# A change to a kernel

A Trainium2 kernel in raw Bass. Each change is traced through the code before it is run; then its result is given, and at the end why.

## The inputs

From the reference program:

~~~python
D_MODEL = 1024
BATCH = 1
SEQ = 512
DEPTH = 2
HEAD_DIM = 64
ATTN_HEADS = 8
ATTN_KV_HEADS = 2
ATTN_GROUP = ATTN_HEADS // ATTN_KV_HEADS
WINDOW = 128
ATTN_BLOCK = 128
ROPE_THETA = 10000.0
RET_HEADS = 4
RET_DK = 64
RET_DV = 64
RET_CHUNK = 128
GLA_HEADS = 4
GLA_DK = 32
GLA_DV = 64
GLA_CHUNK = 64
GLA_GATE_RANK = 16
GLA_GATE_NORMALIZER = 16.0
EPS = 1e-6
ATTN_W = ATTN_HEADS * HEAD_DIM
RET_W = RET_HEADS * RET_DV
GLA_W = GLA_HEADS * GLA_DV
D_MIX = ATTN_W + RET_W + GLA_W
IN_SIZES = (
    ATTN_HEADS * HEAD_DIM, ATTN_KV_HEADS * HEAD_DIM, ATTN_KV_HEADS * HEAD_DIM, ATTN_W,
    RET_HEADS * RET_DK, RET_HEADS * RET_DK, RET_HEADS * RET_DV, RET_W,
    GLA_HEADS * GLA_DK, GLA_HEADS * GLA_DK, GLA_HEADS * GLA_DV, GLA_W,
    GLA_GATE_RANK,
)
D_IN = sum(IN_SIZES)
IN_SPLITS = [int(s) for s in np.cumsum(IN_SIZES)[:-1]]
GRID_W = 64
CTX_LEN = 256
Q_BLOCK = 128
NEG_INF = -1e30
A_Q_HEADS = 8
A_KV_HEADS = 2
A_GROUP = A_Q_HEADS // A_KV_HEADS
B_HEADS = 8
def setup_inputs(seed=0):
    out = dict(first_inputs(seed))
    for name, value in second_inputs(seed + 1).items():
        if name != "x":
            out[name + "_2"] = value
    return out
def setup_inputs(seed=0):
    import zlib
    import numpy as np
    out = dict(_drawn_inputs(seed))
    spreads = {}
    factors = {'b_mod': 2.86,
     'pre_norm_gain': 3.553,
     'post_norm_gain': 6.371,
     'attn_sinks': 8.0,
     'gla_gate_b': 8.0,
     'gla_norm_gain': 8.0,
     'ev_sink_2': 8.0,
     'ev_q_norm_2': 6.237,
     'od_qk_norm_2': 8.0,
     'od_lambda_2': 8.0,
     'od_subln_2': 2.746}
    for name, (base, spread) in spreads.items():
        noise = np.random.default_rng([zlib.crc32(name.encode()), seed]).standard_normal(out[name].shape)
        drawn = base * np.exp(spread * noise) if base else spread * noise
        out[name] = __import__('jax').numpy.asarray(drawn.astype(out[name].dtype))
    for name, factor in factors.items():
        out[name] = (out[name] * factor).astype(out[name].dtype)
    return out
~~~

## The kernel

This version passes the check below. Parts that the changes do not touch are left out, as marked.

~~~python
from contextlib import ExitStack
import math
import numpy as np
import concourse.bass as bass
from concourse import mybir
F32 = mybir.dt.float32
F32R = mybir.dt.float32r
BF16 = mybir.dt.bfloat16
I32 = mybir.dt.int32
U32 = mybir.dt.uint32
ALU = mybir.AluOpType
ACT = mybir.ActivationFunctionType
AX = mybir.AxisListType.X
P = 128
D = 1024
KT = D // P
S = 512
CTX = 256
XT = S // P
CT = CTX // P
TOK = S + CTX
DEPTH = 2
EPS = 1e-6
NEG = -1e30
HALF = 512
# ... lines 26 to 36 left out
    at, cols = 0, {}
# ... lines 38 to 41 left out
STATIC_COLS, STATIC_W = _layout([("ident", P), ("ones", P)])
# ... lines 43 to 57 left out
    src, dst = np.arange(P)[:, None], np.arange(P)[None, :]
# ... lines 59 to 65 left out
    part = np.arange(P)[:, None] // 64
# ... lines 67 to 84 left out
        half = width // 4
# ... lines 86 to 91 left out
        for name, parts in (("cos", cos), ("sin", sin)):
# ... lines 93 to 96 left out
    def __init__(self, sem):
        self.sem, self.planned = sem, 0
    def plan(self, n):
        before = self.planned
        self.planned += n
        return before
class Steps:
    def __init__(self, eng, sem):
        self.eng, self.sem, self.n = eng, sem, 0
    def mark(self, ins):
        self.n += 1
        ins.then_inc(self.sem, 1)
        return self.n
    def chain(self, ins):
        self.eng.wait_ge(self.sem, self.mark(ins))
def build(nc, a, out):
    with ExitStack() as ctx:
        base = (nc.sbuf_base + 31) // 32 * 32
        room = nc.sbuf_usable_end - base
        place = [0]
        def at(name, shape, dt, offset):
            assert offset + int(np.prod(shape[1:])) * mybir.dt.size(dt) <= room, (name, offset)
            return nc.alloc_sbuf_tensor_at(name, shape, dt, offset=base + offset)
        def static(name, shape, dt=F32):
            t = at(name, shape, dt, place[0])
            place[0] += (int(np.prod(shape[1:])) * mybir.dt.size(dt) + 31) // 32 * 32
            return t
        def region(start):
            where = [start]
            def take(name, shape, dt=F32):
                t = at(name, shape, dt, where[0])
                where[0] += (int(np.prod(shape[1:])) * mybir.dt.size(dt) + 31) // 32 * 32
                return t
            take.where = where
            return take
        def signal(name):
            return Signal(ctx.enter_context(nc.semaphore(name)))
        ps = ctx.enter_context(nc.psum_tensor("ps", [P, 8, HALF], F32))
        X = static("x_tokens", [P, XT + CT, D])
        ht_at = place[0]
        HT = static("h_transposed", [P, 2, KT, TOK], F32R)
# ... lines 138 to 141 left out
        aux_at = place[0]
# ... lines 143 to 145 left out
        gate_rows = static("gate_rows", [P, 4, D])
        mod_cols = static("mod_columns", [P, 8, KT, 2])
        c_raw = static("c_raw", [P, 3, KT])
# ... lines 149 to 155 stand in the diff
        identb = static("ident_bf16", [P, P], BF16)
        window = static("window_bf16", [P, 2 * P], BF16)
        small_at, SMALL = place[0], 5696
        arena = small_at + SMALL
        ident = con[:, slice(*STATIC_COLS["ident"])]
        ones = con[:, slice(*STATIC_COLS["ones"])]
# ... lines 162 to 174 stand in the diff
        w_hi_ready, w_lo_ready, w_used = signal("w_hi_ready"), signal("w_lo_ready"), signal("w_used")
        phase_done = signal("phase_done")
        out_landed = signal("out_landed")
        dve_step, act_step, pool_step = signal("dve_step"), signal("act_step"), signal("pool_step")
        units_done = {"act": 0, "pool": 0, "pe": 0}
        phases_done = {"pe": 0, "act": 0, "dve": 0, "pool": 0}
        def phase_end(eng, name):
            phases_done[name] += 1
# ... lines 183 to 189 stand in the diff
        stream = []
        ring = {"weight": [], "mod": []}
        def ring_slot(sp, kind):
            u = len(stream)
            if u >= 4:
                before, n = stream[u - 4]
                sp.wait_ge((w_lo_ready if before == "weight" else mod_unit).sem, n + 1)
# ... lines 197 to 203 left out
        def weights_high(act, k, n):
            i = units_done["act"]
            units_done["act"] += 1
            u = ring["weight"][i]
            act.wait_ge(w_landed[u % 4].sem, 16 * (u // 4 + 1))
            if i >= 2:
                act.wait_ge(w_used.sem, i - 1)
            act.activation(w_hi[:, i % 2, 0:k * n], w_raw[:, u % 4, 0:k * n], ACT.Copy).then_inc(w_hi_ready.sem, 1)
        def weights_low(pool, k, n):
            i = units_done["pool"]
            units_done["pool"] += 1
            u = ring["weight"][i]
            pool.wait_ge(w_hi_ready.sem, i + 1)
            pool.tensor_tensor(w_lo[:, i % 2, 0:k * n], w_raw[:, u % 4, 0:k * n],
                               w_hi[:, i % 2, 0:k * n].bitcast(F32), ALU.subtract).then_inc(w_lo_ready.sem, 1)
# ... lines 219 to 228 left out
        mod_unit, mod_summed, mod_turned, mod_kept = (signal(n) for n in ("mod_unit", "mod_summed", "mod_turned", "mod_kept"))
        mod_ready = signal("mod_bias_cleared")
        turns_before = []
        class ModJob:
# ... lines 233 to 288 left out
            def turn(self, pe):
                pe.wait_ge(mod_summed.sem, self.k + 1)
                for r in range(self.turns):
                    m = self.turn0 + r
                    if m >= 2:
                        pe.wait_ge(mod_kept.sem, m - 1)
# ... lines 295 to 302 left out
            def keep(self, act):
# ... lines 304 to 315 stand in the diff
                    for n, kind, gain, targets in vectors for half in range(2)]
        class Modulation:
            def __init__(self, jobs, other_loads):
                self.jobs, self.other_loads = jobs, other_loads
# ... lines 320 to 333 left out
            def scalar(self, act):
                for job in self.jobs:
# ... lines 336 to 421 stand in the diff
                    weights_high(act, 2, HALF)
# ... lines 423 to 431 left out
        class MixTransposed:
# ... lines 433 to 463 left out
            def vector(self, dve):
                for g, (kt, tiles) in enumerate(self.groups):
# ... lines 466 to 471 left out
                    ins.then_inc(ht_low.sem, 1)
# ... lines 473 to 476 left out
        acc_ready, acc_free = signal("acc_ready"), signal("acc_free")
        class Linear:
            def __init__(self, w, chunks, dst, mods=()):
                self.w, self.chunks, self.dst = w, chunks, dst
                self.mods = list(mods) + [[]] * (len(chunks) - len(mods))
                self.a0 = acc_ready.plan(sum(len(t) - 1 for _, _, t in chunks))
                self.f0 = acc_free.plan(sum(len(t) for _, _, t in chunks))
# ... lines 484 to 494 stand in the diff
                            jobs[0].load(sp, q)
# ... lines 496 to 498 left out
            def scalar(self, act):
                before = []
                for c, ((c0, n, tiles), jobs) in enumerate(zip(self.chunks, self.mods)):
                    steps = self.beside["act"].get(c, [])
                    for q in range(4):
                        if c or q >= 2:
# ... lines 505 to 510 stand in the diff
                    before = jobs
                for job in before:
                    job.keep(act)
# ... lines 514 to 523 stand in the diff
                    for q in range(4):
# ... lines 525 to 528 left out
            def tensor(self, pe):
                first = 0
                for (c0, n, tiles), jobs in zip(self.chunks, self.mods):
                    for q in range(4):
# ... lines 533 to 539 stand in the diff
                                kt = 2 * q + j
                                if first == 0 and i == 0:
                                    wait_features(pe, self.source, kt)
                                ins = matmul3(pe, ps[:, i % 6, 0:n], [HT[:, s, kt, t * P:(t + 1) * P] for s in range(2)],
                                              [w[s][:, j, :] for s in range(2)], start=(kt == 0), stop=(kt == KT - 1))
                            if q == 3 and t != tiles[-1]:
                                ins.then_inc(acc_ready.sem, 1)
                        ins.then_inc(w_used.sem, 1)
# ... lines 548 to 550 left out
                    first += len(tiles)
# ... lines 552 to 597 stand in the diff
                pass
# ... lines 599 to 602 left out
        class Attention:
            TURN_BANK, SUM_BANK = 7, 6
# ... lines 605 to 649 left out
            def wait(self, eng, s, count):
                if count > 0:
                    eng.wait_ge(s.sem, self.b[s] + count)
# ... lines 653 to 814 left out
                    ins = dve.tensor_scalar(x["dst"], sums, self.st[:, 5, r:r + 1], None, ALU.mult)
                elif x["kind"] == "gated":
                    self.wait(dve, s_norm, 2 * s + 2)
                    ins = dve.tensor_tensor(x["dst"], sums, x["other"], ALU.mult)
                else:
                    ins = dve.tensor_copy(x["dst"], sums)
# ... lines 821 to 873 left out
            def square(self, act, s):
                o = self.order[s]
                self.wait(act, s_out, s + 1)
                self.wait(act, s_squared, o)
                act.activation(self.squares[3], self.steps[s]["dst"], ACT.Square, accum_out=self.squares[0][:, o:o + 1]).then_inc(s_squared.sem, 1)
# ... lines 879 to 895 left out
        def turn(srcs):
            return [("turn", s.shape[1], i * P, s) for i, s in enumerate(srcs)]
        class Pieces:
            def __init__(self, groups, pool=None):
                self.groups, self.pool = groups, pool
                self.t0 = made.plan(len(groups))
                self.kept = []
                free = 0
                for g in groups:
                    if "mask" in g or free % 2:
                        s = kept_v
                    else:
                        s = kept_a
                    free += "mask" not in g
                    self.kept.append((s, s.plan(1) + 1))
# ... lines 911 to 942 left out
                            ins = eng.tensor_scalar(dst, src, group["scale"], None, ALU.mult)
# ... lines 944 to 956 left out
            def __init__(self, act=None, dve=None, pool=None, sp=None):
                none = lambda eng: None
                self.scalar, self.vector, self.gpsimd, self.sync = act or none, dve or none, pool or none, sp or none
# ... lines 960 to 962 left out
        f_out, f_added = signal("ffn_out_ready"), signal("ffn_out_added")
# ... lines 964 to 970 stand in the diff
                self.w_in, self.w_out, self.T = w_in, w_out, tiles
# ... lines 972 to 980 left out
                for p, part in enumerate(self.parts):
# ... lines 982 to 984 left out
                    for h in range(2):
                        u += len(part)
                        self.out_unit[p, h] = self.w0 + u
# ... lines 988 to 993 stand in the diff
                for p, part in enumerate(self.parts):
# ... lines 995 to 1017 left out
            def scalar(self, act):
                n, before = self.T * P, None
                w, k = self.segs[0][1], len(self.segs)
                for p, part in enumerate(self.parts):
                    for g in part:
# ... lines 1023 to 1029 left out
                        act.wait_ge(w_used.sem, self.gate_unit[g])
# ... lines 1031 to 1035 left out
                    for i in range(2 * len(part)):
                        weights_high(act, 2, HALF)
                        if i == 1:
                            self.split_hidden(act, before, True)
                            before = None
# ... lines 1041 to 1049 stand in the diff
                    for g in part:
                        if g:
# ... lines 1052 to 1057 left out
                        before = g
                    for i in range(2 * len(part)):
                        weights_low(pool, 2, HALF)
                        if i == 1:
# ... lines 1062 to 1068 stand in the diff
                    for g in part:
                        for _ in range(3 if len(part) == 3 else 4):
                            if units:
                                job, q = units.pop(0)
                                job.sum(dve, q)
                        self.wait(dve, f_silu, g + 1)
                        dve.wait_ge(w_used.sem, self.up_unit[g])
                        self.wait(dve, f_low, 2 * g)
                        for a in range(2):
                            view = lambda z: z[:, a, 0:n].rearrange("p (s w) -> p s w", w=w)
# ... lines 1079 to 1086 stand in the diff
                            else:
                                dve.wait_ge(w_used.sem, self.out_unit[p, h])
                            if p == 0:
                                ins = dve.tensor_copy(y, ps[:, t, :])
                            else:
# ... lines 1092 to 1097 stand in the diff
                    for g in part:
                        for what, free in ((0, f_silu), (4, f_full)):
                            for half in range(2):
                                w = weights_use(pe, 4, GROUP)
                                if half == 0:
                                    self.wait(pe, free, g if free is f_silu else 2 * g)
                                    if what and p and g == part[0] and self.mods[p - 1]:
                                        job = self.mods[p - 1][-1]
                                        pe.wait_ge(mod_kept.sem, job.turn0 + job.turns)
                                for a in range(2):
                                    for s, (c0, n) in enumerate(self.segs):
                                        bank = what + a * k + s
                                        if half == 0 and p and g == part[0] and bank < self.T:
                                            self.wait(pe, f_added, i - self.T + bank + 1)
# ... lines 1112 to 1147 left out
        take = region(arena)
# ... lines 1149 to 1154 left out
        turns = at("turns", [P, XT, 2, 64], F32, take.where[0] - 2 * XT * 2 * 64 * 4 - 640 * 4)
        angle = at("angle", [P, XT, 2, 64], F32, aux_at)
        take = region(aux_at)
# ... lines 1158 to 1187 left out
        take = region(ht_at)
# ... lines 1189 to 1197 left out
        take = region(ht_at)
# ... lines 1199 to 1207 left out
        take = region(levels_at)
# ... lines 1209 to 1214 left out
        schedule = []
# ... lines 1216 to 1223 left out
            def sp(eng):
                for dst, src in early:
                    eng.dma_start(dst, src, allow_slow_non_contiguous=True).then_inc(early_landed.sem, 16)
# ... lines 1227 to 1289 left out
            def sp(eng):
                if l:
                    sp_waits_phase(eng, barrier)
                for dst, src in small_loads:
                    eng.dma_start(dst, src, allow_slow_non_contiguous=True).then_inc(load_in.sem, 16)
# ... lines 1295 to 1313 left out
                def step(eng):
                    eng.wait_ge(sines_ready.sem, 3)
                    linear.wait_copied(eng, chunk)
                    for t in range(XT):
                        x = P1[:, t, c0:c1]
                        dve_s.chain(rotate(eng, dve_s, x, x, cos1[:, t, which], sin1[:, t, which], (c1 - c0) // 64, 1, 32, rope_tmp_one))
                return step
            def silu_columns(c0, n, chunk, t):
                def step(eng):
                    linear.wait_copied(eng, chunk)
                    x = P1[:, t, c0:c0 + n]
                    eng.activation(x, x, ACT.Silu)
# ... lines 1326 to 1476 left out
            def __init__(self):
                n = len(LEVELS)
                self.b = {s: s.plan(n) for s in (g_sub, g_ref, g_fac, g_ql, g_kl)}
                self.b[g_mm], self.b[g_cp] = g_mm.plan(n + 1), g_cp.plan(n + 1)
            def wait(self, eng, s, n):
                if n > 0:
                    eng.wait_ge(s.sem, self.b[s] + n)
# ... lines 1484 to 1545 left out
        take = region(arena)
# ... lines 1547 to 1552 left out
        take = region(ht_at)
        rope_p2 = at("rope_tmp_pool_two", [P, 64], F32, EV_END)
        latent_junk = at("latent_squares", [P, 384], F32, EV_END + 4 * 64)
        take = region(ht_at)
# ... lines 1557 to 1560 left out
        take = region(ht_at)
# ... lines 1562 to 1567 left out
        take = region(arena)
        PO = take("proj_odd", [P, XT + CT, OD_IN])
        rope_tmp_odd = take("rope_tmp_odd", [P, 640])
        take = region(ht_at)
# ... lines 1572 to 1602 left out
            def sp(eng):
                sp_waits_phase(eng, barrier)
                for dst, src in small_loads:
                    eng.dma_start(dst, src, allow_slow_non_contiguous=True).then_inc(load_in.sem, 16)
# ... lines 1607 to 1748 left out
        def layer_odd():
            g = lambda i: a["norm_g_2"][1, i]
            small_loads = [
                (con2[:, :], a["two"]),
                (qk_gain[:, :, :], a["od_qk_norm_2"][0].partition_broadcast(P)),
# ... lines 1754 to 1765 stand in the diff
                                   lambda t, c0, n: PO[:, t, c0:c0 + n], [[job] for job in jobs]))
            linear = schedule[-1]
            parts = [(t, 0, 10) if t < XT else (t, 8, 10) for t in allt]
            m0, r0 = ms_ready.plan(1), rstd_ready.plan(4)
            def lambda_sums(eng):
                eng.wait_ge(load_in.sem, loaded)
# ... lines 1772 to 1774 left out
                eng.tensor_reduce(lam_sum[:, :], lam_prod[:, :, :], AX, ALU.add).then_inc(lambda_summed.sem, 1)
# ... lines 1776 to 1790 left out
                def step(eng):
                    c = slice(15 * i, 15 * i + 15)
                    eng.wait_ge(ms_ready.sem, m0 + 1)
                    eng.tensor_tensor(headr[:, c], headms[:, c], half64[:, c], ALU.pow).then_inc(rstd_ready.sem, 1)
# ... lines 1795 to 1808 left out
            def rotate_diff(c0, chunk):
                def step(eng):
                    linear.wait_copied(eng, chunk)
                    for t in xt:
# ... lines 1813 to 1818 stand in the diff
            groups = []
# ... lines 1820 to 1855 left out
        schedule.append(Work(act=lambda eng: eng.wait_ge(x_landed.sem, 16 * XT)))
# ... lines 1857 to 1920 left out
~~~

## The check

Each version is built for the chip and then run in the instruction-level simulator with its race detector on. The run must end, and the outputs must be finite and agree with the reference within bounds. A version can fail by a data race, a semaphore race, a deadlock, NaN or inf, wrong values, a read of memory that it has not written, or a refusal by the build. The simulator fills memory that was never written with NaN and refuses most reads of bytes that still belong to an earlier tile.

## Change 1, to the kernel above

~~~diff
--- before.py
+++ after.py
@@ -149,7 +149,7 @@
         c_act = static("c_act", [P, 2, KT, 2])
         mod_bias = static("mod_bias", [P, 2, HALF])
         mod_gain = static("mod_gain", [P, HALF])
-        sumsq = static("sumsq", [P, 2, 8])
+        sumsq = static("sumsq", [P, 3, 8])
         meansq = static("meansq", [P, 2, 8])
         rstd = static("rstd", [P, 32])
         minus_half = static("minus_half", [P, 32])
@@ -162,13 +162,17 @@
         mod_acc_aux = at("mod_acc_aux", [P, 2, 2, HALF], F32, aux_at + 2 * D * 2)
         mod_acc_gates = at("mod_acc_gates", [P, 2, 2, HALF], F32, gate_rows_at)
         take = region(arena)
-        xn = take("x_normed", [P, XT + CT, D])
-        junk = take("square_junk", [P, D])
-        h_full = take("h_full", [P, 2, HALF])
+        take("y_room", [P, XT + CT, D])
+        square_junk = take("square_junk", [P, D])
+        h_full = take("h_full", [P, 4, HALF])
+        row_scales = take("row_scales", [P, XT + CT, P])
+        y_junk = take("y_square_junk", [P, HALF])
+        ffn_y_junk = at("ffn_y_square_junk", [P, HALF], F32, aux_at)
+        ffn_square_junk = at("ffn_square_junk", [P, D], F32, aux_at + D * 4)
+        ffn_row_scales = at("ffn_row_scales", [P, XT + CT, P], F32, aux_at + 2 * D * 4)
         take = region(arena)
         Y = take("y_tokens", [P, XT + CT, D])
         act_t = take("ffn_hidden", [P, 2, 6, TOK], F32R)
-        res_junk = at("residual_junk", [P, D], F32, arena + (XT + CT) * D * 4)
         dve_s = act_s = pool_s = None
         load_in = signal("inputs_landed")
         w_landed = [signal(f"w_landed{i}") for i in range(4)]
@@ -183,7 +187,9 @@
             eng.drain().then_inc(phase_done.sem, 1)
             eng.wait_ge(phase_done.sem, 4 * phases_done[name])
         def flows(phase):
-            return isinstance(phase, (NormTransposed, MixTransposed)) or isinstance(phase, FirstWeights) or (isinstance(phase, Residual) and not phase.last)
+            if isinstance(phase, (Linear, FeedForward)):
+                return phase.residual is not None
+            return isinstance(phase, (NormTransposed, MixTransposed, FirstWeights)) or (isinstance(phase, Residual) and not phase.last)
         def sp_waits_phase(sp, n):
             assert not (n and flows(schedule[n - 1]))
             sp.wait_ge(phase_done.sem, 4 * sum(not flows(p) for p in schedule[:n]))
@@ -304,12 +310,14 @@
                 for r in range(self.turns):
                     m = self.turn0 + r
                     act.wait_ge(mod_turned.sem, m + 1)
+                    root = 1.0 if self.kind == "shift" else D ** 0.5
                     if self.kind == "gate":
-                        ins = act.activation(gate_rows[:, self.targets[r], self.half * HALF:(self.half + 1) * HALF], ps[:, 6 + m % 2, :], ACT.Copy)
+                        ins = act.activation(gate_rows[:, self.targets[r], self.half * HALF:(self.half + 1) * HALF], ps[:, 6 + m % 2, :],
+                                             ACT.Copy, scale=root)
                     else:
                         n = len(self.conds)
                         ins = act.activation(mod_cols[:, self.targets[0], 4 * self.half:4 * self.half + 4, 0:n].rearrange("p j r -> p r j"),
-                                             ps[:, 6 + m % 2, 0:4 * n].rearrange("p (r j) -> p r j", j=4), ACT.Copy)
+                                             ps[:, 6 + m % 2, 0:4 * n].rearrange("p (r j) -> p r j", j=4), ACT.Copy, scale=root)
                     ins.then_inc(mod_kept.sem, 1)
         def mod_jobs(w, bias, vectors, conds, acc):
             return [ModJob(w, bias, kind, gain, conds, targets, half, n * D + half * HALF, acc)
@@ -336,86 +344,130 @@
                     job.keep(act)
             def gpsimd(self, pool):
                 pass
-        sq_ready, ms_ready, rstd_ready, xn_ready = (signal(n) for n in ("squares_ready", "meansq_ready", "rstd_ready", "xn_ready"))
+        sq_ready, ms_ready, rstd_ready, scales_ready = (signal(n) for n in ("squares_ready", "meansq_ready", "rstd_ready", "row_scales_ready"))
         ht_turned, ht_high, ht_full, ht_low = (signal(n) for n in ("ht_turned", "ht_high", "ht_full", "ht_low"))
+        ht_turned_ctx = signal("ht_turned_ctx")
         def wait_features(pe, source, kt):
             pe.wait_ge(ht_low.sem, source.g0 + (kt + 1) * len(source.groups) // KT)
         def wait_bank(pe, source, bank):
             if bank in source.bank_done:
                 pe.wait_ge(source.bank_signal.sem, source.bank_done[bank])
-        x_added = signal("x_added")
-        def row_rstd(pool, which, t, squares):
-            pool.wait_ge(sq_ready.sem, squares)
-            ms = meansq[:, which, t:t + 1]
-            pool_s.chain(pool.tensor_scalar(ms, sumsq[:, which, t:t + 1], 1.0 / D, EPS, ALU.mult, ALU.add))
-            pool.tensor_tensor(rstd[:, 8 * which + t:8 * which + t + 1], ms, minus_half[:, 0:1], ALU.pow).then_inc(rstd_ready.sem, 1)
+        x_added, y_squared, y_rstd = signal("x_added"), signal("y_squared"), signal("y_rstd_ready")
         class NormTransposed:
-            def __init__(self, with_ctx, shift, scale, prime, sp=None):
-                self.prime, self.sp = prime, sp
-                self.before = schedule[-1]
-                self.added = self.before.x0 if isinstance(self.before, Residual) else None
+            def __init__(self, with_ctx, shift, scale, prime):
+                self.prime = prime
+                self.host, self.added, self.ahead = None, None, []
                 self.T = XT + (CT if with_ctx else 0)
+                self.order = list(range(self.T))
+                if isinstance(schedule[-1], Residual):
+                    before = schedule[-1]
+                    before.norm, self.host, self.added = self, before.host, before
+                    self.ahead = list(range(before.T, self.T))
+                    self.order = self.ahead + list(range(before.T))
+                ffn = isinstance(self.host, FeedForward)
+                self.junk, self.diag = (ffn_square_junk, ffn_row_scales) if ffn else (square_junk, row_scales)
+                self.place = {t: i for i, t in enumerate(self.order)}
                 self.shift, self.scale = shift, scale
                 self.q0, self.r0 = sq_ready.plan(self.T), rstd_ready.plan(self.T)
-                self.x0 = xn_ready.plan(self.T)
+                self.x0 = scales_ready.plan(self.T)
                 kinds = [(0, range(0, XT)), (1, range(XT, XT + CT))][:1 + with_ctx]
                 self.groups = [(kt, r, tiles) for kt in range(KT) for r, tiles in kinds]
-                self.t0 = ht_turned.plan(len(self.groups))
+                self.t0, self.tc0 = ht_turned.plan(KT), ht_turned_ctx.plan(KT * with_ctx)
                 self.g0 = ht_low.plan(len(self.groups))
                 self.h0 = ht_high.plan(len(self.groups))
                 self.f0 = ht_full.plan(len(self.groups))
-                self.bank_signal = ht_full
-                self.bank_done = {b: self.f0 + len(self.groups) - 8 + b + 1 for b in range(8)}
+                if with_ctx:
+                    x_banks, ctx_banks = [4, 5, 7, 0, 2, 3, 4, 5], [6, 6, 1, 1, 6, 6, 7, 7]
+                    self.spot = {(kt, 0): (x_banks[kt], 0) for kt in range(KT)}
+                    self.spot.update({(kt, 1): (ctx_banks[kt], kt % 2 * CT * P) for kt in range(KT)})
+                else:
+                    self.spot = {(kt, 0): (kt, 0) for kt in range(KT)}
+                self.bank_signal, self.bank_done = ht_full, {}
+                for g, (kt, r, tiles) in enumerate(self.groups):
+                    self.bank_done[self.spot[kt, r][0]] = self.f0 + g + 1
+            def square(self, act, t):
+                if self.added is not None and t not in self.ahead:
+                    act.wait_ge(x_added.sem, self.added.x0 + t + 1)
+                i = self.place[t]
+                if i:
+                    act.wait_ge(sq_ready.sem, self.q0 + i)
+                act.activation(self.junk[:, :], X[:, t, :], ACT.Square, accum_out=sumsq[:, 2, t:t + 1]).then_inc(sq_ready.sem, 1)
+            def factor(self, pool, t):
+                pool.wait_ge(sq_ready.sem, self.q0 + self.place[t] + 1)
+                ms = meansq[:, 1, t:t + 1]
+                pool_s.chain(pool.tensor_scalar(ms, sumsq[:, 2, t:t + 1], D * EPS, None, ALU.add))
+                pool.tensor_tensor(rstd[:, 8 + t:9 + t], ms, minus_half[:, 0:1], ALU.pow).then_inc(rstd_ready.sem, 1)
+            def diagonal(self, act, t):
+                act.wait_ge(rstd_ready.sem, self.r0 + self.place[t] + 1)
+                act.activation(self.diag[:, t, :], ident, ACT.Copy, scale=rstd[:, 8 + t:9 + t]).then_inc(scales_ready.sem, 1)
             def scalar(self, act):
-                for _ in range(2):
-                    weights_high(act, *self.prime)
-                for step in range(self.T + 1):
-                    t = step
-                    if t < self.T:
-                        if self.added is not None and t < self.before.T:
-                            act.wait_ge(x_added.sem, self.added + t + 1)
-                        act.wait_ge(sq_ready.sem, self.q0 + t)
-                        act.activation(junk[:, :], X[:, t, :], ACT.Square, accum_out=sumsq[:, 1, t:t + 1]).then_inc(sq_ready.sem, 1)
-                    t = step - 1
-                    if t >= 0:
-                        act.wait_ge(rstd_ready.sem, self.r0 + t + 1)
-                        act.activation(xn[:, t, :], X[:, t, :], ACT.Copy, scale=rstd[:, 8 + t:9 + t]).then_inc(xn_ready.sem, 1)
+                if self.added is None:
+                    for step in range(self.T + 1):
+                        if step < self.T:
+                            self.square(act, step)
+                        if step == self.T:
+                            weights_high(act, *self.prime)
+                        if step:
+                            self.diagonal(act, step - 1)
+                weights_high(act, *self.prime)
                 for g, (kt, r, tiles) in enumerate(self.groups):
                     n = len(tiles) * P
                     act.wait_ge(ht_full.sem, self.f0 + g + 1)
-                    act.activation(HT[:, 0, kt, tiles[0] * P:tiles[0] * P + n], h_full[:, g % 2, 0:n], ACT.Copy).then_inc(ht_high.sem, 1)
+                    act.activation(HT[:, 0, kt, tiles[0] * P:tiles[0] * P + n], h_full[:, g % 4, 0:n], ACT.Copy).then_inc(ht_high.sem, 1)
             def vector(self, dve):
                 for g, (kt, r, tiles) in enumerate(self.groups):
                     n = len(tiles) * P
-                    dve.wait_ge(ht_turned.sem, self.t0 + g + 1)
-                    if g >= 2:
-                        dve.wait_ge(ht_low.sem, self.g0 + g - 1)
-                    dve.tensor_scalar(h_full[:, g % 2, 0:n], ps[:, g % 8, 0:n], mod_cols[:, self.scale, kt, r:r + 1],
+                    bank, c0 = self.spot[kt, r]
+                    if r:
+                        dve.wait_ge(ht_turned_ctx.sem, self.tc0 + kt // 2 * 2 + 2)
+                    else:
+                        dve.wait_ge(ht_turned.sem, self.t0 + kt + 1)
+                    if g >= 4:
+                        dve.wait_ge(ht_low.sem, self.g0 + g - 3)
+                    dve.tensor_scalar(h_full[:, g % 4, 0:n], ps[:, bank, c0:c0 + n], mod_cols[:, self.scale, kt, r:r + 1],
                                       mod_cols[:, self.shift, kt, r:r + 1], ALU.mult, ALU.add).then_inc(ht_full.sem, 1)
             def gpsimd(self, pool):
-                weights_low(pool, *self.prime)
-                for t in range(self.T):
-                    row_rstd(pool, 1, t, self.q0 + t + 1)
+                if self.added is None:
+                    for t in range(self.T):
+                        self.factor(pool, t)
                 weights_low(pool, *self.prime)
                 for g, (kt, r, tiles) in enumerate(self.groups):
+                    if g == 2 * len(self.groups) // KT:
+                        weights_low(pool, *self.prime)
                     n = len(tiles) * P
                     hi = HT[:, 0, kt, tiles[0] * P:tiles[0] * P + n]
                     pool.wait_ge(ht_full.sem, self.f0 + g + 1)
                     pool.wait_ge(ht_high.sem, self.h0 + g + 1)
-                    pool.tensor_tensor(HT[:, 1, kt, tiles[0] * P:tiles[0] * P + n], h_full[:, g % 2, 0:n], hi.bitcast(F32),
+                    pool.tensor_tensor(HT[:, 1, kt, tiles[0] * P:tiles[0] * P + n], h_full[:, g % 4, 0:n], hi.bitcast(F32),
                                        ALU.subtract).then_inc(ht_low.sem, 1)
+            def turn(self, pe, t, kts, first, last):
+                pe.wait_ge(scales_ready.sem, self.x0 + self.place[t] + 1)
+                r = int(t >= XT)
+                for kt in kts:
+                    bank, c0 = self.spot[kt, r]
+                    if first:
+                        first(bank)
+                    col = c0 + (t - (XT if r else 0)) * P
+                    ins = pe.matmul(ps[:, bank, col:col + P], X[:, t, kt * P:(kt + 1) * P], self.diag[:, t, :], start=True, stop=True)
+                    if last:
+                        ins.then_inc((ht_turned_ctx if r else ht_turned).sem, 1)
             def tensor(self, pe):
-                for g, (kt, r, tiles) in enumerate(self.groups):
-                    if g >= 8:
-                        pe.wait_ge(ht_full.sem, self.f0 + g - 7)
-                    for i, t in enumerate(tiles):
-                        if kt == 0:
-                            pe.wait_ge(xn_ready.sem, self.x0 + t + 1)
-                        ins = pe.transpose(ps[:, g % 8, i * P:(i + 1) * P], xn[:, t, kt * P:(kt + 1) * P], ident)
-                    ins.then_inc(ht_turned.sem, 1)
+                free = lambda bank: self.host.bank_free(pe, bank) if self.host is not None else None
+                xt, ct = list(range(XT)), list(range(XT, self.T))
+                if not ct:
+                    for t in xt:
+                        self.turn(pe, t, range(KT), free if t == 0 else None, t == xt[-1])
+                    return
+                for tiles, kts in sorted(((xt, range(6)), (ct, range(4))), key=lambda z: self.place[z[0][0]]):
+                    for t in tiles:
+                        self.turn(pe, t, kts, free if t == tiles[0] else None, t == tiles[-1])
+                full = lambda kt, r: pe.wait_ge(ht_full.sem, self.f0 + 2 * kt + r + 1)
+                for tiles, kts, read in ((xt, (6,), [(0, 0)]), (xt, (7,), [(1, 0)]), (ct, (4, 5), [(0, 1), (1, 1)]), (ct, (6, 7), [(2, 0)])):
+                    full(*read[-1])
+                    for t in tiles:
+                        self.turn(pe, t, kts, None, t == tiles[-1])
             def sync(self, sp):
-                if self.sp:
-                    self.sp(sp)
+                pass
         class FirstWeights:
             def scalar(self, act):
                 for _ in range(2):
@@ -484,11 +536,27 @@
                 self.w0 = w_used.plan(4 * len(chunks))
                 self.residual = None
                 self.source = schedule[-1]
-                self.beside = {"dve": {}, "act": {}, "pool": {}}
+                self.beside = {"dve": {}, "act": {}, "pool": {}, "sp": {}}
+            def wait_sums(self, eng, c, i):
+                if i < len(self.chunks[c][2]) - 1:
+                    eng.wait_ge(acc_ready.sem, self.a0 + sum(len(t) - 1 for _, _, t in self.chunks[:c]) + i + 1)
+                else:
+                    eng.wait_ge(w_used.sem, self.w0 + 4 * (c + 1))
+            def bank_free(self, pe, bank):
+                n = sum(len(t) for _, _, t in self.chunks)
+                if bank < 6:
+                    i = max(i for i in range(n) if i % 6 == bank) if bank < n else None
+                    if i is not None:
+                        pe.wait_ge(y_squared.sem, self.residual.y0 + i + 1)
+                elif any(self.mods):
+                    job = [job for jobs in self.mods for job in jobs][-1]
+                    pe.wait_ge(mod_kept.sem, job.turn0 + job.turns)
             def wait_copied(self, eng, c):
                 eng.wait_ge(acc_free.sem, self.f0 + sum(len(t) for _, _, t in self.chunks[:c + 1]))
             def sync(self, sp):
-                for (c0, n, tiles), jobs in zip(self.chunks, self.mods):
+                for c, ((c0, n, tiles), jobs) in enumerate(zip(self.chunks, self.mods)):
+                    for step in self.beside["sp"].get(c, []):
+                        step(sp)
                     for q in range(4):
                         weights_load(sp, self.w[q * 256:(q + 1) * 256, c0:c0 + n], 2, n)
                         if len(jobs) == 1:
@@ -505,6 +573,10 @@
                             weights_high(act, 2, n)
                         if q < len(steps):
                             steps[q](act)
+                        if q == 0 and c and self.residual:
+                            for t in tiles:
+                                act.wait_ge(acc_free.sem, self.f0 + t + 1)
+                                self.residual.square(act, 0, t, ps[:, t % 6, 0:n])
                         if q == 1:
                             for job in before:
                                 job.keep(act)
@@ -514,10 +586,10 @@
                 for step in self.beside["act"].get(len(self.chunks), []):
                     step(act)
                 if self.residual:
-                    T = self.residual.T
-                    for t in range(T):
-                        act.wait_ge(acc_free.sem, self.f0 + T + t + 1)
-                        self.residual.square(act, t, res_junk[:, :])
+                    def sums(t):
+                        act.wait_ge(acc_free.sem, self.f0 + self.residual.T + t + 1)
+                        return ps[:, (self.residual.T + t) % 6, :]
+                    self.residual.scalar_tail(act, sums)
             def gpsimd(self, pool):
                 for c, (c0, n, tiles) in enumerate(self.chunks):
                     steps = self.beside["pool"].get(c, [])
@@ -533,7 +605,10 @@
                         w = weights_use(pe, 2, n)
                         for i, t in enumerate(tiles, first):
                             if q == 0 and i >= 6:
-                                pe.wait_ge(acc_free.sem, self.f0 + i - 5)
+                                if self.residual:
+                                    pe.wait_ge(y_squared.sem, self.residual.y0 + i - 5)
+                                else:
+                                    pe.wait_ge(acc_free.sem, self.f0 + i - 5)
                             elif q == 0:
                                 wait_bank(pe, self.source, i)
                             for j in range(2):
@@ -552,46 +627,89 @@
                     for job in jobs:
                         job.turn(pe)
             def vector(self, dve):
-                i = ready = 0
+                i = 0
                 for c, ((c0, n, tiles), jobs) in enumerate(zip(self.chunks, self.mods)):
                     for job in jobs:
                         for q in range(4):
                             job.sum(dve, q)
                     for step in self.beside["dve"].get(c, []):
                         step(dve)
-                    for t in tiles:
-                        if t != tiles[-1]:
-                            ready += 1
-                            dve.wait_ge(acc_ready.sem, self.a0 + ready)
+                    if self.residual:
+                        def gated(t, c=c, c0=c0, n=n):
+                            self.wait_sums(dve, c, t)
+                            gate = gate_rows[:, self.residual.gates[t], c0:c0 + n]
+                            dve.tensor_tensor(self.dst(t, c0, n), ps[:, (c * self.residual.T + t) % 6, 0:n], gate, ALU.mult).then_inc(acc_free.sem, 1)
+                        if c:
+                            self.residual.vector_tail(dve, gated)
                         else:
-                            dve.wait_ge(w_used.sem, self.w0 + 4 * (c + 1))
+                            for t in tiles:
+                                gated(t)
+                        continue
+                    for j, t in enumerate(tiles):
+                        self.wait_sums(dve, c, j)
                         dve.tensor_copy(self.dst(t, c0, n), ps[:, i % 6, 0:n]).then_inc(acc_free.sem, 1)
                         i += 1
-        y_gated = signal("y_gated")
         class Residual:
             def __init__(self, gates, last=False):
-                self.gates, self.T, self.last = gates, len(gates), last
-                self.q0, self.r0, self.x0 = sq_ready.plan(self.T), rstd_ready.plan(self.T), x_added.plan(self.T)
-                self.y0 = y_gated.plan(self.T)
-                schedule[-1].residual = self
-            def square(self, act, t, junk):
-                if t:
-                    act.wait_ge(sq_ready.sem, self.q0 + t)
-                act.activation(junk, Y[:, t, :], ACT.Square, accum_out=sumsq[:, 0, t:t + 1]).then_inc(sq_ready.sem, 1)
+                self.gates, self.T, self.last, self.norm = gates, len(gates), last, None
+                self.host = schedule[-1]
+                self.host.residual = self
+                self.junk = ffn_y_junk if isinstance(self.host, FeedForward) else y_junk
+                self.y0, self.x0 = y_squared.plan(2 * self.T), x_added.plan(self.T)
+                self.r0 = y_rstd.plan(self.T)
+            def square(self, act, half, t, src):
+                i = half * self.T + t
+                if i:
+                    act.wait_ge(y_squared.sem, self.y0 + i)
+                act.activation(self.junk[:, :], src, ACT.Square, accum_out=sumsq[:, half, t:t + 1]).then_inc(y_squared.sem, 1)
+            def factor(self, pool, t):
+                pool.wait_ge(y_squared.sem, self.y0 + self.T + t + 1)
+                ms = meansq[:, 0, t:t + 1]
+                pool_s.chain(pool.tensor_scalar(ms, sumsq[:, 0, t:t + 1], sumsq[:, 1, t:t + 1], D * EPS, ALU.add, ALU.add))
+                pool.tensor_tensor(rstd[:, t:t + 1], ms, minus_half[:, 0:1], ALU.pow).then_inc(y_rstd.sem, 1)
+            def add(self, dve, t):
+                dve.wait_ge(y_rstd.sem, self.r0 + t + 1)
+                dve.scalar_tensor_tensor(out=X[:, t, :], in0=Y[:, t, :], scalar=rstd[:, t:t + 1], in1=X[:, t, :],
+                                         op0=ALU.mult, op1=ALU.add).then_inc(x_added.sem, 1)
+            def vector_tail(self, dve, second_half, gate=None):
+                gated = []
+                for step in range(self.T + 2):
+                    if step < self.T:
+                        second_half(step)
+                    if gate and 0 <= step - 1 < self.T:
+                        gated.append(dve_s.mark(gate(step - 1)))
+                    t = step - (2 if gate else 1)
+                    if 0 <= t < self.T:
+                        if gate:
+                            dve.wait_ge(dve_step.sem, gated[t])
+                        self.add(dve, t)
+            def scalar_tail(self, act, second_half):
+                norm = self.norm
+                for t in norm.ahead if norm else []:
+                    norm.square(act, t)
+                for step in range(self.T + 2):
+                    if step < self.T:
+                        self.square(act, 1, step, second_half(step))
+                    if norm and step == 0:
+                        for t in norm.ahead:
+                            norm.diagonal(act, t)
+                    if norm and step == self.T:
+                        weights_high(act, *norm.prime)
+                    if norm and 0 <= step - 1 < self.T:
+                        norm.square(act, step - 1)
+                    if norm and step >= 2:
+                        norm.diagonal(act, step - 2)
             def gpsimd(self, pool):
-                for t in range(self.T):
-                    row_rstd(pool, 0, t, self.q0 + t + 1)
+                norm = self.norm
+                for t in norm.ahead if norm else []:
+                    norm.factor(pool, t)
+                for step in range(self.T + 1):
+                    if step < self.T:
+                        self.factor(pool, step)
+                    if norm and step:
+                        norm.factor(pool, step - 1)
             def vector(self, dve):
-                for step in range(self.T + 1):
-                    t = step
-                    if t < self.T:
-                        dve.tensor_tensor(Y[:, t, :], Y[:, t, :], gate_rows[:, self.gates[t], :], ALU.mult).then_inc(y_gated.sem, 1)
-                    t = step - 1
-                    if t >= 0:
-                        dve.wait_ge(y_gated.sem, self.y0 + t + 1)
-                        dve.wait_ge(rstd_ready.sem, self.r0 + t + 1)
-                        dve.scalar_tensor_tensor(out=X[:, t, :], in0=Y[:, t, :], scalar=rstd[:, t:t + 1], in1=X[:, t, :],
-                                                 op0=ALU.mult, op1=ALU.add).then_inc(x_added.sem, 1)
+                pass
             def tensor(self, pe):
                 pass
             def scalar(self, act):
@@ -964,7 +1082,6 @@
         GROUP = 256
         GROUPS = FFN // GROUP
         silu_t = at("ffn_silu", [P, 2, TOK], F32, aux_at)
-        ffn_junk = at("ffn_square_junk", [P, D], F32, aux_at + D * 4)
         full_t = at("ffn_full", [P, 2, TOK], F32, aux_at + 2 * TOK * 4)
         class FeedForward:
             def __init__(self, w_in, w_out, tiles, mods=((), (), (), ())):
@@ -988,6 +1105,12 @@
             def wait(self, eng, s, n):
                 if n > 0:
                     eng.wait_ge(s.sem, self.b[s] + n)
+            def bank_free(self, pe, bank):
+                if bank < self.T:
+                    self.wait(pe, f_added, (2 * len(self.parts) - 1) * self.T + bank + 1)
+                elif self.mods[-1]:
+                    job = self.mods[-1][-1]
+                    pe.wait_ge(mod_kept.sem, job.turn0 + job.turns)
             def mod_units(self, p):
                 return [(job, q) for job in self.mods[p] for q in range(4)]
             def sync(self, sp):
@@ -1041,9 +1164,14 @@
                         if i == len(part) + 1:
                             for job in self.mods[p]:
                                 job.keep(act)
+                last = (2 * len(self.parts) - 2) * self.T
                 for t in range(self.T):
-                    self.wait(act, f_added, (2 * len(self.parts) - 1) * self.T + t + 1)
-                    self.residual.square(act, t, ffn_junk[:, :])
+                    self.wait(act, f_added, last + t + 1)
+                    self.residual.square(act, 0, t, Y[:, t, 0:HALF])
+                def sums(t):
+                    self.wait(act, f_added, last + self.T + t + 1)
+                    return Y[:, t, HALF:D]
+                self.residual.scalar_tail(act, sums)
             def gpsimd(self, pool):
                 before = None
                 for part in self.parts:
@@ -1062,7 +1190,7 @@
                             self.split_hidden(pool, before, False)
                             before = None
             def vector(self, dve):
-                w, k, i = self.segs[0][1], len(self.segs), 0
+                w, k = self.segs[0][1], len(self.segs)
                 n = self.T * P
                 for p, part in enumerate(self.parts):
                     units = self.mod_units(p)
@@ -1079,8 +1207,8 @@
                             dve.tensor_tensor(view(full_t), ps[:, 4 + a * k:4 + (a + 1) * k, 0:w], view(silu_t), ALU.mult)\
                                .then_inc(f_full.sem, 1)
                     for h in range(2):
-                        for t in range(self.T):
-                            i += 1
+                        def add(t, p=p, h=h):
+                            i = (2 * p + h) * self.T + t + 1
                             y = Y[:, t, h * HALF:(h + 1) * HALF]
                             if t < self.T - 1:
                                 self.wait(dve, f_out, i - (2 * p + h))
@@ -1092,6 +1220,18 @@
                                 self.wait(dve, f_added, i - 2 * self.T)
                                 ins = dve.tensor_tensor(y, y, ps[:, t, :], ALU.add)
                             ins.then_inc(f_added.sem, 1)
+                        def gate(t, h=h):
+                            z = slice(h * HALF, (h + 1) * HALF)
+                            dve.wait_ge(y_squared.sem, self.residual.y0 + h * self.T + t + 1)
+                            return dve.tensor_tensor(Y[:, t, z], Y[:, t, z], gate_rows[:, self.residual.gates[t], z], ALU.mult)
+                        if part is self.parts[-1] and h:
+                            self.residual.vector_tail(dve, add, gate)
+                            continue
+                        for t in range(self.T):
+                            add(t)
+                        if part is self.parts[-1]:
+                            for t in range(self.T):
+                                gate(t)
             def tensor(self, pe):
                 k, i = len(self.segs), 0
                 for p, part in enumerate(self.parts):
@@ -1754,12 +1894,12 @@
                 (lam_in[:, :, :], a["od_lambda_2"][0].partition_broadcast(P)),
                 (sub_gain[:, :], a["od_subln_2"][0].rearrange("(p o) -> p o", o=1)),
             ]
-            barrier, loaded = len(schedule) - 1, load_in.plan(16 * len(small_loads)) + 16 * len(small_loads)
+            before, loaded = schedule[-1], load_in.plan(16 * len(small_loads)) + 16 * len(small_loads)
             def sp(eng):
-                sp_waits_phase(eng, barrier)
+                eng.wait_ge(x_added.sem, before.x0 + before.T)
                 for dst, src in small_loads:
                     eng.dma_start(dst, src, allow_slow_non_contiguous=True).then_inc(load_in.sem, 16)
-            schedule.append(NormTransposed(True, 4, 5, (2, HALF), sp))
+            schedule.append(NormTransposed(True, 4, 5, (2, HALF)))
             allt, xt = range(XT + CT), range(XT)
             jobs = mods_two(1, [(2, "gate", g(1), [0]), (5, "gate", g(3), [2])], 1)
             schedule.append(Linear(a["od_w_in_2"][0], [(0, 512, xt), (512, 256, allt), (768, 512, xt), (1280, 512, allt), (1792, 512, allt)],
@@ -1813,6 +1953,7 @@
                         x = PO[:, t, c0:c0 + HALF]
                         dve_s.chain(rotate(eng, dve_s, x, x, *tables(64, t), 8, 2, 16, rope_tmp_odd))
                 return step
+            linear.beside["sp"] = {1: [sp]}
             linear.beside["act"] = {2: [lambda_exp]}
             linear.beside["dve"] = {1: [lambda_sums], 2: [head_squares], 3: [lambda_total, rotate_diff(768, 2)], 4: [norm_heads, rotate_diff(1280, 3)]}
             linear.beside["pool"] = {3: [head_rstd(i) for i in range(4)]}
~~~

### Trace

1. Hunks in order.
- `sumsq` grows to `[P, 3, 8]`. `xn`, `junk` and `res_junk` go. Arena now holds `y_room`, `square_junk`, `h_full` with 4 slots, `row_scales` and `y_junk`; three scratch names sit on aux.
- `flows` now covers `Linear` and `FeedForward` that have a residual, so their end barriers go.
- `keep` multiplies scale and gate by sqrt(D).
- `NormTransposed` uses diagonal matmuls, new banks and `ht_turned_ctx`, and overlaps the residual tail.
- `Linear` gates straight from PSUM, and ACT squares PSUM.
- `Residual` has two half sums and pipelined tails.
- `FeedForward` gets `bank_free`, half squares and in-place gates.
- The odd layer's small loads move to `linear.beside["sp"]`, chunk 1.

2. Is the arithmetic kept? `factor` forms sum + D*EPS and takes the power -1/2, which is the true factor divided by sqrt(D). `root` restores sqrt(D) in scale columns and gate rows and leaves shift alone. Squares are taken before gating: in `Linear` from `ps`, in `FeedForward` from Y before `gate`, which waits for `y_squared`. The two half sums are added by `tensor_scalar(... sumsq[:, 1, t:t + 1], D * EPS, ALU.add, ALU.add)`. Values agree.

3. Does the matmul transpose? `matmul(ps, X, diag)` gives X.T @ diag, so out[m, n] = X[n, m]*r[n]. Both operands are fp32 in SBUF with output in PSUM: legal. Each block is `start=True, stop=True`. The Trainium skill's PSUM page says that `first_mm` clears bits and not data, so the two ctx blocks sharing bank 6 keep their values.

4. Banks with context. x kt 0..7 use 4,5,7,0,2,3,4,5; ctx uses 6,6,1,1,6,6,7,7. First pass: x kt 0..5 and ctx kt 0..3, in banks 4,5,7,0,2,3 and 6,1, all distinct. Then x kt 6 into bank 4 after `full(0, 0)`, x kt 7 into bank 5 after `full(1, 0)`, ctx 4,5 into bank 6 after `full(1, 1)`, ctx 6,7 into bank 7 after `full(2, 0)`. `full` waits for f0+2kt+r+1, which is the group number. DVE reads ctx only at tc0+2 for kt 0 and 1, and tc0+6 for kt 4, so no PE write meets a read in the pair's bank. DVE can reach group 3 from the first pass alone, so the later turns always start.

5. Does the host free its banks? For a Linear with T=4, n=8: bank 0 has i=6 and waits for y0+7; bank 2 has i=2 and waits for y0+3. The square follows `acc_free`, so both readers are finished. Banks 6,7 wait for the last `mod_kept` where mods exist. Otherwise the Linear's features already passed through `ht_low`, behind any older read. For FeedForward with T=6, banks 0..5 wait for the final `f_added`; banks 6,7 wait for the last `mod_kept` where the last part has mods, and otherwise only fed `full_t`, whose hidden values PE has since consumed. With T=4, banks 4 and 5, which fed `full_t`, are covered the same way.

6. PSUM reuse inside Linear. With T=6, chunk 1 has i=6 waiting for y0+1 and i=11 for y0+6. ACT takes chunk 0 squares at c=1, q=0 after its weight copy. DVE gates chunk 0 after `w0 + 4`; nothing there needs chunk 1. ACT reads a bank only after `acc_free`, so ACT and DVE never share one at once. No cycle.

7. Tail of Linear. ACT step s squares s, then `norm.square(s-1)` waits for add s-1. DVE adds s-1 at its step s, after gating s, which needs PE only. Pool factors y s-1 before `norm.factor(s-2)`. At s=T the weight copy needs w_used N-1, which PE reaches without the tail.

8. Tail of FeedForward. DVE add t comes at step t+2, after gate t+1, which needs ACT square t+1. ACT issues square t+1 before `norm.square(t)`. For t=T-2 the gate T-1 needs square T-1, already issued; step T+1 adds T-1. The h=0 gates come after all h=0 `f_added` increments, so PE, then ACT, can progress. No deadlock.

9. Same-engine order. Half 0 gates have no mark. The later half 1 gate does, and add waits `dve_step.sem` for `gated[t]`. The PSUM page calls the VectorE queue strict FIFO, and the marked gate is a later instruction on it. In Linear the Y writes reach add through `acc_free`, `y_squared`, `y_rstd`.

10. Prime units: still two `weights_high` and two `weights_low`. The second low is at g=3 with 12+4=16 groups? Corrected: there are 16 groups with ctx, so it is at g=4; without ctx, 8 groups, g=2. ACT has already made both highs before group 0. The h_full ring at g=4 waits for g0+1: slot free.

11. Scratch overlap. `ffn_square_junk` takes aux 4096..8191 and `ffn_row_scales` 8192..11263, over silu and full (0..12287). Final `f_added` follows consumption of both. The next Linear's `mod_acc_aux` would be written by DVE after its norm loop, which waited for the last turn, so PE is done with the diagonals. `row_scales` and `y_junk` lie at arena+36864 and +39936, over `act_t`; FeedForward writes `act_t` only after gate matmuls, behind every turn.

12. Removed barriers. ACT's `keep` of mod_cols precedes its diagonals, so scales, turn and DVE read are ordered. HT writes follow turned blocks, issued by PE after the host's last matmul and completing in order. Gate rows of FeedForward are read after `y_squared`, behind its keeps. Whether an output Linear makes its own gate is left out.

13. Moved loads. Could SP overwrite aux while PE reads it? SP waits for the last `x_added`, and before chunk 1 it has loaded w0,m0..w3,m3; m3 waits for m1's `mod_unit`, a DVE sum after the norm. The diagonals are then finished. `lambda_sums` runs at DVE chunk 1, after SP issues the loads, and SP needs nothing from it.

14. The assertion `not (n and flows(schedule[n - 1]))`: the old odd barrier pointed at FeedForward and would now fail, and that call is removed. Two other `sp_waits_phase(eng, barrier)` calls remain with `barrier` defined in omitted lines; neither was a NormTransposed `sp` argument, or the new signature would refuse it. Space grows by 32 bytes in the static part; the total cannot be formed.

15. Weighing: no printed fault. The riskiest access is PE writing banks just read by ACT in the host's tail, closed by `pe.wait_ge(y_squared.sem, self.residual.y0 + i + 1)`. The remaining doubt is the hidden barrier indices and hidden gate jobs. The forecast is a pass.

Verdict before the run: it passes the check (chance of passing: 73 in 100).

### Result

The version passed the check. It also gave the right result on a Trainium2 chip.

## Why change 1 passed

A near version failed with a data race:

~~~text
PsumBankConflict: PSUM bank conflict (core 0): Activation READ(ps) and the earlier DVE READ(ps) both use PSUM bank 0, partitions 0-31, and nothing orders them: the earlier instruction is DVE instruction #401 and engine Activation is only synchronized with DVE instructions through #400.
Prior Instruction I-18312 : DVE TensorTensor wait:S[acc_ready]>=22 out=[dt.float32@y_tokens_78_set:[[6144, 128], [1, 512]]] in=[dt.float32@ps_set:[[4096, 128], [1, 512]], dt.float32@gate_rows_56_set:[[4096, 128], [1, 512]]] op=AluOpType.mult  update:S[acc_free]++1
[cut]
~~~

From that version to this one (the hunks that bear on the fault; 5 others are left out):

~~~diff
--- before.py
+++ after.py
@@ -574,5 +576,5 @@
                         if q == 0 and c and self.residual:
                             for t in tiles:
-                                self.wait_sums(act, 0, t)
+                                act.wait_ge(acc_free.sem, self.f0 + t + 1)
                                 self.residual.square(act, 0, t, ps[:, t % 6, 0:n])
                         if q == 1:
@@ -586,5 +588,5 @@
                 if self.residual:
                     def sums(t):
-                        self.wait_sums(act, 1, t)
+                        act.wait_ge(acc_free.sem, self.f0 + self.residual.T + t + 1)
                         return ps[:, (self.residual.T + t) % 6, :]
                     self.residual.scalar_tail(act, sums)
~~~

The most fragile place is a `Linear` that has a residual, where DVE gates a PSUM bank and ACT squares the same bank. Both only read it. The PSUM page says two engines on one bank and quadrant at once raise `PSUM_COLLISION`, "reads against reads included".

This version orders the pair. DVE's gate increments `acc_free`, and ACT waits for exactly that count: `act.wait_ge(acc_free.sem, self.f0 + t + 1)` for chunk 0, and `self.f0 + self.residual.T + t + 1` for the last chunk. PE reuses the bank only after `y_squared`, which follows ACT's read and therefore also DVE's.

The near version had `self.wait_sums(act, 0, t)` and `self.wait_sums(act, 1, t)`, which only prove that PE finished. The message matches. DVE `TensorTensor` #401, waiting for `acc_ready>=22`, reads bank 0 and increments `acc_free`. ACT's read of bank 0 was synchronized with DVE only through #400. Bank 0 is read at t=0 of chunk 0, with T=4 also at t=2 of chunk 1, since (4+2)%6=0, and with T=6 also at t=0 of chunk 1, since 6%6=0.

The deciding rule is in the message and on the skill page. The run on the chip gave the right result; no chip run of the near version is shown.

The trace in hindsight. Step 6 decided it: "ACT reads a bank only after `acc_free`, so ACT and DVE never share one at once." Its sentence "DVE gates chunk 0 after `w0 + 4`" holds only for the last tile: `wait_sums` makes the earlier tiles wait for `acc_ready`. The conclusion there does not change.

Step 4 is too short: "DVE can reach group 3 from the first pass alone, so the later turns always start". The last wait, `full(2, 0)`, needs group 4 (`f0 + 5`). The first pass (x kt 0..5, ctx kt 0..3) carries DVE through group 8 (x kt 4), so the conclusion stands.

Step 15 named PE's overwrite after ACT as the riskiest access, while the near version broke at ACT against DVE, closed in step 6.

Steps 5, 12 and 13 rest partly on left-out lines: gate jobs, barriers, the `mod_unit` increment and where the small loads land. The pass settles those doubts for the simulator; the chip run adds only that the result there was right.

To carry over. When a change makes a second engine read a PSUM bank directly, check that its wait is on the first reader's completion and not only on the matmul's, because two engines reading one bank and quadrant at once is a conflict.
